# A change to a kernel

A Trainium2 kernel in raw Bass. Each change is traced through the code before it is run; then its result is given, and at the end why.

## The inputs

From the reference program:

~~~python
D_MODEL = 2048
BATCH = 1
SEQ = 256
DEPTH = 1
CHUNK = 64
N_META = 16
Q_BLOCK = 128
EPS = 1e-6
D_SSM = D_MODEL // 2
SSM_GROUP = 16
N_SSM_GROUPS = D_SSM // SSM_GROUP
SSM_STATE = 64
DT_MIN = 1e-3
DT_MAX = 1e-1
MLA_HEADS = 8
QK_NOPE = 128
QK_ROPE = 64
V_HEAD = 128
Q_LORA = 512
KV_LORA = 256
D_ATTN = MLA_HEADS * V_HEAD
ROPE_BASE = 10000.0
D_MIX = D_SSM + D_ATTN
D_IN = D_SSM + Q_LORA + KV_LORA + QK_ROPE
D_FF = 5504
CONV_W = 3
_first_inputs = first_inputs
_narrow_inputs = first_inputs
DEPTH_2 = 2
HEAD_DIM = 128
N_MIXERS = 4
HEADS_PER_MIXER = D_MODEL // HEAD_DIM // N_MIXERS
GROUP_WIDTH = HEADS_PER_MIXER * HEAD_DIM
MIX_WIDTH = N_MIXERS * GROUP_WIDTH
ROPE_THETA = 500000.0
ROPE_FRACTION = 4
NSA_KV_WIDTH = HEAD_DIM
NSA_CMP_BLOCK = 32
NSA_CMP_STRIDE = 16
NSA_CMP_HIDDEN = 256
NSA_SLC_BLOCK = 64
NSA_TOPK = 16
NSA_LOCAL_BLOCKS = 2
NSA_WINDOW = 512
DIFF_QK_DIM = HEAD_DIM // 2
D_FF_2 = 5632
CONV_WIDTH = 3
NEG_INF = -1e30
FORCE_SCORE = 1e9
def setup_inputs(seed=0):
    out = dict(first_inputs(seed))
    for name, value in second_inputs(seed + 1).items():
        if name != "x":
            out[name + "_2"] = value
    return out
def setup_inputs(seed=0):
    import zlib
    import numpy as np
    out = dict(_drawn_inputs(seed))
    spreads = {}
    factors = {'lam_re': 3.229,
     'norm_mix_pre_2': 8.0,
     'norm_mix_post_2': 8.0,
     'norm_mlp_pre_2': 8.0,
     'norm_mlp_post_2': 8.0,
     'nsa_pe_k_2': 8.0,
     'nsa_pe_v_2': 8.0,
     'nsa_cmp_k1_2': 8.0,
     'nsa_cmp_k2_2': 8.0,
     'nsa_cmp_v1_2': 8.0,
     'nsa_cmp_v2_2': 7.11,
     'fox_forget_bias_2': 8.0,
     'diff_lambda_2': 8.0,
     'diff_norm_2': 64.0,
     'mlp_conv_b_2': 28.234}
    for name, (base, spread) in spreads.items():
        noise = np.random.default_rng([zlib.crc32(name.encode()), seed]).standard_normal(out[name].shape)
        drawn = base * np.exp(spread * noise) if base else spread * noise
        out[name] = jnp.asarray(drawn.astype(out[name].dtype))
    for name, factor in factors.items():
        out[name] = (out[name] * factor).astype(out[name].dtype)
    return out
~~~

## The kernel

This version passes the check below. Parts that the changes do not touch are left out, as marked.

~~~python
import math
from contextlib import ExitStack
import concourse.bass as bass
import numpy as np
from concourse import mybir
F32 = mybir.dt.float32
F32R = mybir.dt.float32r
ALU = mybir.AluOpType
ACT = mybir.ActivationFunctionType
P = 128
D = 2048
DC = D // P
# ... lines 13 to 15 left out
NEG = -1e30
# ... lines 17 to 24 left out
PAIRS = 32
# ... lines 26 to 37 left out
T2 = SEQ
# ... lines 39 to 53 left out
        at = [slots + h for h in range(halves)]
# ... lines 55 to 90 left out
    at = 0
# ... lines 92 to 100 left out
def front_plan():
    uses, banks = {}, 0
    for name, count, each in (("in", 15, 1), ("sums", 1, 1), ("q_b", 1, 4), ("sums", 1, 1), ("q_b", 2, 4), ("k_b", 1, 8), ("rstd_t", 1, 1),
                              ("rope", 1, 5), ("v_b", 1, 6)):
        first = sum(1 for n, _ in uses if n == name)
        for k in range(first, first + count):
# ... lines 107 to 118 left out
    at = 0
# ... lines 120 to 124 left out
                banks += 1
        at += np_
    return plan, uses, banks
PLAN1, USE1, USES1 = back_plan()
PLAN2, USE2, USES2 = mixer_plan()
# ... lines 130 to 136 stand in the diff
V1 = {}
_at = 0
for _name, _n in (("mix", 16), ("ffn", 16), ("final", 16), ("ssm", 8), ("attn", 8), ("q_a", 4), ("kv_a", 2),
                  ("d_skip", 8), ("b_glu", 8), ("conv0", 43), ("conv1", 43), ("conv2", 43), ("conv_b", 43)):
    V1[_name] = _at
    _at += _n
# ... lines 143 to 145 left out
for _name, _n in (("mix_pre", 16), ("mix_post", 16), ("mlp_pre", 16), ("mlp_post", 16), ("diff_norm", 1),
                  ("pe_k", 32), ("pe_v", 32), ("conv0", 88), ("conv1", 88), ("conv2", 88), ("conv_b", 88),
                  ("forget", 4), ("lam", 4), ("lam_init", 1), ("one_less_init", 1), ("carry", 16)):
    V2[_name] = _at
    _at += _n
NV2 = _at
C1 = dict(ident=0, ones=128, shift=256, rot=640, cos=768, sin=768 + T1, mask1=768 + 2 * T1,
          mask2=768 + 2 * T1 + KEYS1[1])
# ... lines 154 to 160 stand in the diff
    _at += _n
NC2 = _at
HEAD = 256
assert all(table["ident"] == 0 and table["ones"] == 128 for table in (C1, C2))
TWO_PI = 2 * math.pi
# ... lines 166 to 181 left out
    def at(self, name, shape, offset, dtype=F32):
        self.serial += 1
        return self.nc.alloc_sbuf_tensor_at(f"{name}_{self.serial}", shape, dtype, offset=self.base + offset)
R_RAW = 0
R_WHI = R_RAW + RAW * TILE * 4
R_X = R_WHI + RAW * TILE * 4
CH = T1 * 4
R_XN = R_X + 16 * CH
# ... lines 190 to 196 stand in the diff
def build(nc, ins, outs, dbg=None, upto=None):
    ctx = ExitStack()
    with ctx:
        b = Builder(nc, ctx)
        assert R_S + 24000 < R_END, (R_S, R_END)
        sem = lambda n: ctx.enter_context(nc.semaphore(n))
# ... lines 203 to 206 left out
        bank_free = sem("bank_free")
# ... lines 208 to 214 left out
        A = [ctx.enter_context(nc.psum_tensor(f"att{s}", [P, 512], F32)) for s in range(4)]
        stream = ins["stream"]
        class Phase:
            def __init__(self, name):
                self.name = name
            def __enter__(self):
                self.ctx = ExitStack()
                self.sems = []
                self.block = self.ctx.enter_context(nc.Block())
# ... lines 224 to 247 left out
        def cst(name, n):
            at = cur["map"][name]
            return c0[:, at:at + n] if at < HEAD else cur["c"][:, at - HEAD:at - HEAD + n]
# ... lines 251 to 261 left out
        by_cos_ = b.at("rope_a", [P, 2, T1], R_XN)
        by_sin_ = b.at("rope_b", [P, 2, T1], R_XN + 2 * CH)
# ... lines 264 to 298 left out
        assert (NC1 * 4 + 31) // 32 * 32 + 256 + 4 * CH <= R_C_SIZE
        tab = b.at("rotation_table", [P, 2, PAIRS, J1], R_X)
# ... lines 301 to 317 left out
        masks1 = lambda i, nq, nk: cst(("mask2", "mask1", "mask2")[i], nk)[0:nq]
        windows = (0, 128, T1 - 128)
        turn = lambda a, j, h, w: trig[:, a, 3 + j, 16 * h:16 * h + 16].unsqueeze(2).to_broadcast([P, 16, w])
        def rotations(eng, h, tmp, part, level, spans, first=0, last=len(SPANS)):
            cos, sin = (tab[:, a, 16 * h:16 * h + 16, :] for a in range(2))
            if first == 0:
                eng.memset(cos[:, :, 0:1], 1.0)
                eng.memset(sin[:, :, 0:1], 0.0).then_inc(level, 1)
            for i in range(first, last):
                j, k, o, w = spans[i]
                eng.wait_ge(level, i + 1)
                eng.tensor_tensor(cos[:, :, k:k + w], cos[:, :, o:o + w], turn(0, j, h, w), ALU.mult)
                eng.tensor_tensor(tmp[:, 0, :, 0:w], sin[:, :, o:o + w], turn(1, j, h, w), ALU.mult)
                eng.tensor_tensor(sin[:, :, k:k + w], cos[:, :, o:o + w], turn(1, j, h, w), ALU.mult)
                eng.tensor_tensor(tmp[:, 1, :, 0:w], sin[:, :, o:o + w], turn(0, j, h, w), ALU.mult).then_inc(part, 1)
                eng.wait_ge(part, i + 1)
                eng.tensor_tensor(cos[:, :, k:k + w], cos[:, :, k:k + w], tmp[:, 0, :, 0:w], ALU.subtract)
                eng.tensor_tensor(sin[:, :, k:k + w], sin[:, :, k:k + w], tmp[:, 1, :, 0:w], ALU.add).then_inc(level, 1)
# ... lines 336 to 344 left out
        with Phase("front") as ph:
# ... lines 346 to 350 left out
            (x_high, x_low, x_squared, x_summed, rooted, inverted, l_squared, l_added, l_summed, l_high, l_low, made, by_cos,
             swapped, by_sin) = (ph.sem(k) for k in (
                 "x_high", "x_low", "x_squared", "x_summed", "rooted", "inverted", "l_squared", "l_added", "l_summed", "l_high",
# ... lines 354 to 358 left out
            (scored, masked, maxed, expd, inv, normed, p_turned, copied, valued, taken, reloaded) = (ph.sem(k) for k in (
# ... lines 360 to 367 left out
            ident = lambda k: cst("ident", 128)[0:k, 0:k]
# ... lines 369 to 371 left out
            def _(sp):
# ... lines 373 to 385 left out
                sp.dma_start(c1[:, 0:C1["rot"] - HEAD], ins["const1"][:, HEAD:C1["rot"]]).then_inc(c_in, 16)
# ... lines 387 to 397 left out
                sp.dma_start(c1[:, C1["rot"] - HEAD:NC1 - HEAD], ins["const1"][:, C1["rot"]:NC1]).then_inc(c_rest, 16)
# ... lines 399 to 408 left out
            def _(pool):
# ... lines 410 to 452 left out
                def back(c):
                    cos, sin = tab[:, 0, pair(c), :], tab[:, 1, pair(c), :]
# ... lines 455 to 471 left out
                for c in range(8):
                    if c == 6:
                        pool.wait_ge(made, 12)
                        pool.wait_ge(c_rest, 16)
                        for i in range(5):
# ... lines 477 to 480 left out
                            pool.tensor_tensor(by_cos_[:, i % 2, :], x, cst("cos", T1), ALU.mult).then_inc(by_cos, 1)
# ... lines 482 to 486 left out
            def _(pe):
# ... lines 488 to 495 left out
                def sum_x(c):
                    pe.wait_ge(x_paired, c + 1)
                    pe.matmul(A[0][:, 0:T1], cst("ones", 128), sq0[c // 4][:, 2 * c % 8, :], start=(c == 0), stop=(c == 7)).then_inc(x_summed, 1)
# ... lines 499 to 510 left out
                def turn_b(c):
                    if c == 0:
                        pe.wait_ge(rooted, 1)
# ... lines 514 to 607 left out
                for n in range(2, 15):
# ... lines 609 to 616 left out
                    if n == 14:
# ... lines 618 to 620 left out
                        pe.matmul(bank(use)[:, 0:T1], cst("ones", 128), sql[:, 0, :], start=True, stop=True).then_inc(l_summed, 1)
                    side(n)
                for i in range(3):
# ... lines 624 to 636 left out
                    if i == 0:
# ... lines 638 to 640 left out
                        pe.matmul(bank(use)[:, 0:T1], cst("ones", 128), sql[:, 0, :], start=True, stop=True).then_inc(l_summed, 1)
# ... lines 642 to 658 left out
                m.then_inc(swapped, 1)
                pe.wait_ge(c_rest, 16)
                for i in range(5):
                    use = USE0["rope", 0] + i
                    pe.wait_ge(bank_free, use - 3)
                    pe.matmul(bank(use)[:, 0:T1], cst("rot", 128), lat[:, 0, :] if i == 0 else qp[:, i - 1, :], start=True,
                              stop=True).then_inc(swapped, 1)
# ... lines 666 to 748 left out
                pe.wait_ge(by_sin, 10)
# ... lines 750 to 761 left out
            def _(act):
# ... lines 763 to 768 left out
                def root(std, bank_, dim):
                    act.activation(std, bank_[:, 0:T1], ACT.Sqrt, bias=eps[:, 0:1], scale=1.0 / dim).then_inc(rooted, 1)
# ... lines 771 to 931 left out
            def _(dve):
# ... lines 933 to 1021 left out
                def states(c):
                    flat = lambda x: x.rearrange("p q j -> p (q j)")
                    cos, sin = flat(tab[:, 0, pair(c), :]), flat(tab[:, 1, pair(c), :])
# ... lines 1025 to 1067 left out
                def invert(std, k):
                    dve.wait_ge(rooted, k)
# ... lines 1070 to 1132 left out
                dve.wait_ge(swapped, 1)
                dve.tensor_copy(rstd_t[:, 0:3], bank(USE0["rstd_t", 0])[:, 0:3]).then_inc(bank_free, 1)
                for i in range(5):
                    if i == 3:
                        side(18)
                    dve.wait_ge(swapped, i + 2)
                    dve.tensor_tensor(by_sin_[:, i % 2, :], bank(USE0["rope", 0] + i)[:, 0:T1], cst("sin", T1), ALU.mult).then_inc(by_sin, 1)
                    dve.wait_ge(by_sin, 2 * i + 1)
                    dve.wait_ge(by_cos, i + 1)
                    dve.tensor_tensor(kr[:, :] if i == 0 else qp[:, i - 1, :], by_cos_[:, i % 2, :], by_sin_[:, i % 2, :],
                                      ALU.add).then_inc(by_sin, 1)
                    dve.wait_ge(by_sin, 2 * i + 2)
# ... lines 1145 to 1168 left out
                def weigh(u):
# ... lines 1170 to 1173 left out
                    dve.reciprocal(r, st[0:nq, 2, u % 4:u % 4 + 1]).then_inc(inv, 1)
                    dve.wait_ge(inv, u + 1)
# ... lines 1176 to 1232 left out
        c2 = b.at("const2", [P, NC2 - HEAD], R_C + 4 * HEAD)
# ... lines 1234 to 1253 left out
        with Phase("back") as ph:
# ... lines 1255 to 1266 left out
            def _(sp):
                clear_old(sp)
                for n in range(b.issued, N1 + RAW):
                    if n == NB + 24 + RAW:
                        sp.dma_start(c2[:, :], ins["const2"][:, HEAD:NC2]).then_inc(c_loaded, 16)
                    if n == N1 - DC + 2 + RAW:
                        sp.wait_ge(conv, 2 * F1)
                        sp.wait_ge(ident, F1)
# ... lines 1275 to 1292 left out
            def _(pe):
# ... lines 1294 to 1307 left out
                def sum_s(c):
                    pe.wait_ge(squared, c + 1)
                    pe.matmul(A[0][:, 0:TK], cst("ones", 128), sq1[:, c % 4, :], start=(c == 0), stop=(c == 7)).then_inc(summed, 1)
# ... lines 1311 to 1319 left out
                pe.matmul(A[1][:, 0:TK], cst("ones", 128), sqa[:, 0, :], start=True, stop=True).then_inc(a_summed, 1)
# ... lines 1321 to 1334 left out
                for n in range(NB + 20, N1):
                    kind, k, wide = PLAN1[n - NB]
                    use = USE1[kind, k]
                    if kind == "up":
# ... lines 1339 to 1353 left out
                        if k == 0:
                            pe.wait_ge(x_added, DC - 1)
                            pe.matmul(A[2][:, 0:TK], cst("ones", 128), sqx1[:, :], start=True, stop=True).then_inc(x_summed, 1)
# ... lines 1357 to 1397 left out
            def _(act):
# ... lines 1399 to 1402 left out
                def root(std, bank_, after, count, dim, little=eps):
                    act.wait_ge(after, count)
                    act.activation(std, bank_[:, 0:TK], ACT.Sqrt, bias=little[:, 0:1], scale=1.0 / dim).then_inc(rooted, 1)
# ... lines 1406 to 1433 left out
                for n in range(NB + 20, N1):
# ... lines 1435 to 1440 left out
                    if kind == "up":
# ... lines 1442 to 1451 left out
                        else:
# ... lines 1453 to 1455 left out
                            act.activation(cg1[:, j % 2, :], ug[:, j % 2, TK - T2:TK], ACT.Identity, bias=gain("conv_b", j),
                                           scale=gain("conv2", j)).then_inc(ident, 1)
# ... lines 1458 to 1466 left out
            def _(dve):
# ... lines 1468 to 1476 left out
                def invert(std, count):
                    dve.wait_ge(rooted, count)
# ... lines 1479 to 1516 left out
                for n in range(NB + 20, N1):
                    kind, k, wide = PLAN1[n - NB]
                    use = USE1[kind, k]
                    if kind == "up":
# ... lines 1521 to 1538 left out
                        else:
# ... lines 1540 to 1548 left out
                            dve.wait_ge(ident, j + 1)
# ... lines 1550 to 1577 left out
        cur.update(c=c2, map=C2)
# ... lines 1579 to 1585 left out
        R_B = R_S + 12288
# ... lines 1587 to 1602 left out
        rope_a = b.at("rope_a2", [P, 2, T2], R_B)
        rope_b = b.at("rope_b2", [P, 2, T2], R_B + 2048)
# ... lines 1605 to 1638 left out
        def half_units():
            causal = lambda i: cst("causal", 256)[:, (1 - i) * P:256]
            key_tiles = lambda i: [(0, P), (P, P)][:i + 1]
            units = []
            for h in range(4):
                for i in range(2):
                    nk = (i + 1) * P
                    for j in range(2):
                        units.append(dict(scores=[(q4d[:, h, i * P:(i + 1) * P], (k4d0, k4d)[j][:, h, 0:nk], 0)], nk=nk,
                                          mask=causal(i), keys=key_tiles(i),
                                          values=[v4d[:, k, h * P:(h + 1) * P] for k in range(i + 1)],
                                          factor=None if j == 0 else lamb[:, 5:6], mixer=3, h=h, i=i,
                                          first=(j == 0), last=(j == 1)))
            for h in range(4):
                for i in range(2):
                    q = slice(i * P, (i + 1) * P)
                    nk = (i + 1) * P
                    units.append(dict(scores=[(q4a[:, h, q], kcmp[:, :], 0)], nk=CMPW, mask=cst("cmp", 32)[:, i * CMPW:(i + 1) * CMPW],
                                      keys=[(0, CMPW)], values=[vcmp[:, :]], factor=gates[:, i, 3 * h:3 * h + 1],
                                      valid=cst("cmp01", 32)[:, i * CMPW:i * CMPW + 1], mixer=0, h=h, i=i, first=True, last=False))
                    for j in range(2):
                        units.append(dict(scores=[(qr[:, h, q], kvs[:, j, 0:nk], 0)], nk=nk, mask=causal(i), keys=key_tiles(i),
                                          values=[tok[:, k, j * P:(j + 1) * P] for k in range(i + 1)],
                                          factor=gates[:, i, 3 * h + 1 + j:3 * h + 2 + j], mixer=0, h=h, i=i,
                                          first=False, last=(j == 1)))
            for h in range(4):
                for i in range(2):
                    nk = (i + 1) * P
                    scores = [(q4c[:, h, i * P:(i + 1) * P], k4c[:, h, 0:nk], 0)]
                    for k in range(i + 1):
                        scores.append((flog[:, 0, 4 * k + h:4 * k + h + 1].to_broadcast([P, P]),
                                       cst("tri_le", 256)[:, 0:nk - k * P], k * P))
                    units.append(dict(scores=scores, nk=nk, mask=causal(i), keys=key_tiles(i),
                                      values=[v4c[:, k, h * P:(h + 1) * P] for k in range(i + 1)], factor=None, mixer=2,
                                      h=h, i=i, first=True, last=True))
            group = -1
            for u in units:
                group += u["first"]
                u["group"] = group
            return units
        def layer(l):
# ... lines 1680 to 1686 left out
            first_of = {m: min(i for i, u in enumerate(units) if u["mixer"] == m) for m in (3, 0, 2)}
            rope_in = [q4a[:, c, :] for c in range(4)] + [kvs[:, 0, :], kvs[:, 1, :]]
            rope_to = [qr[:, c, :] for c in range(4)] + [kvs[:, 0, :], kvs[:, 1, :]]
            rope_after = [USE2["a", c] for c in range(4)] + [USE2["a", 6], USE2["a", 7]]
            for c in range(4):
# ... lines 1692 to 1698 stand in the diff
            u0 = U1 + l * USES2
            n_all = N1 + LAYERS * N2
            with Phase(f"layer{l}") as ph:
                (swapped, by_cos, by_sin, added, padded, summed, high, low, gated, fx, fe, fl_, lm, hidden, hidden_t,
                 hidden_hi, hidden_lo, scored, masked, expd, inv, normed, turned, copied, valued, taken_hi, taken, squared,
                 rms_sum, d_rooted, chain, d_high, d_low, part_done, z_scored, z_abs, z_log, z_plus, z_cut, z_masked, z_sum, z_arg,
                 z_weigh, z_value, z_high, z_low, y_squared, y_summed, rooted, inverted, scaled, joined, x_high, x_low,
                 x_squared, x_summed, r_turned, halves, u_copied, u_scaled, ident, conv, acted, hid_done, f_high, f_low, d_half,
                 halved, v_loaded, gathered, spread) = (ph.sem(k) for k in (
                     "swapped", "by_cos", "by_sin", "added", "padded", "summed", "high", "low", "gated", "fx", "fe", "fl", "lm",
                     "hidden", "hidden_t", "hidden_hi", "hidden_lo", "scored", "masked", "expd", "inv", "normed", "turned",
                     "copied", "valued", "taken_hi", "taken", "squared", "rms_sum", "d_rooted", "chain", "d_high", "d_low",
                     "part_done", "z_scored", "z_abs", "z_log", "z_plus", "z_cut", "z_masked", "z_sum", "z_arg", "z_weigh",
                     "z_value", "z_high", "z_low", "y_squared", "y_summed", "rooted", "inverted", "scaled", "joined", "x_high",
                     "x_low", "x_squared", "x_summed", "r_turned", "u_copied", "u_scaled", "ident", "conv", "acted", "hid_done",
                     "f_high", "f_low", "d_half", "halved", "v_loaded", "gathered", "spread", "halves"))
                slot = lambda n: (n0 + n) % RAW
                bank = lambda use: G[(u0 + use) % 4]
# ... lines 1717 to 1721 left out
                @ph.block.sync
# ... lines 1723 to 1733 left out
                @ph.block.gpsimd
                def _(pool):
# ... lines 1736 to 1741 left out
                    pool.memset(tbh[:, :, 512:BW].bitcast(F32), 0.0)
                    pool.memset(tbl[:, :, 512:BW].bitcast(F32), 0.0)
                    pool.memset(hidh[:, :, :].bitcast(F32), 0.0)
                    pool.memset(hidl[:, :, :].bitcast(F32), 0.0).then_inc(padded, 1)
                    for c in range(14):
# ... lines 1747 to 1759 stand in the diff
                @ph.block.tensor
                def _(pe):
                    def sum_y(e):
                        pe.wait_ge(gathered, (DC - 3) * (e + 1))
                        pe.matmul(A[0][:, 0:2], cst("ident", P), nought, start=True, stop=False, skip_group_check=True)
                        for h in range(2):
                            pe.matmul(A[0][:, h:h + 1], sq_sum[:, h * P:h * P + P], cst("ones", 1), start=False, stop=False,
                                      skip_group_check=True)
                        for i in (DC - 2, DC - 1):
                            pe.wait_ge(y_squared, DC * e + i + 1)
                            for h in range(2):
                                m = pe.matmul(A[0][:, h:h + 1], sq[:, i % 4, h * P:h * P + P], cst("ones", 1), start=False,
                                              stop=(i == DC - 1), skip_group_check=True)
                            m.then_inc(y_summed, 1)
                    def sum_x(c, e):
                        pe.wait_ge(x_squared, DC * e + c + 1)
                        pe.matmul(A[1][:, 0:T2], cst("ones", 128), sq_x[:, c % 8, :], start=(c == 0), stop=(c == DC - 1)).then_inc(x_summed, 1)
# ... lines 1777 to 1786 left out
                    def join(e):
# ... lines 1788 to 1792 left out
                        for i in range(2):
                            m = pe.matmul(A[2][:, i * P:i * P + P], root_t[:, i:i + 1].to_broadcast([P, P]), cst("ident", P), start=True, stop=True)
                        m.then_inc(spread, 1)
                        keep_warm(11, ready)
                        for i in range(2):
                            if (e, i) != (0, 1):
                                pe.wait_ge(w_lo, n0 + n + i + 1)
                            pe.wait_ge(bank_free, u0 + use + i - 3)
# ... lines 1801 to 1815 left out
                            if c:
                                sum_x(c - 1, e)
                        sum_x(DC - 1, e)
                    def turn_rstd():
                        pe.wait_ge(inverted, 2)
# ... lines 1821 to 1836 stand in the diff
                            pe.wait_ge(bank_free, u0 + USE2["cmp2", 0] + 1)
                        if u == first_of[2]:
                            pe.wait_ge(bank_free, u0 + USE2["cv", 0] + 2)
                            pe.wait_ge(fl_, 1)
                        if u >= 2:
# ... lines 1842 to 1846 left out
                    def turn(u):
# ... lines 1848 to 1851 left out
                        for j, (k0, kn) in enumerate(x["keys"]):
                            m = pe.transpose(A[2][0:kn, j * P:(j + 1) * P], Pr[:, u % 3, k0:k0 + kn], cst("ident", P))
                        m.then_inc(turned, 1)
                    def value(u):
                        x = units[u]
                        pe.wait_ge(copied, u + 1)
                        if x["first"] and x["group"] >= 1:
                            pe.wait_ge(taken, x["group"])
                        for j, (k0, kn) in enumerate(x["keys"]):
                            m = pe.matmul(A[3][:, 0:P], x["values"][j], PT[0:kn, u % 2, j * P:(j + 1) * P],
                                          start=(x["first"] and j == 0), stop=(x["last"] and j == len(x["keys"]) - 1))
                        m.then_inc(valued, 1)
                    def stick(q):
                        if q < 4:
                            h = q
                            if h == 0:
                                pe.wait_ge(bank_free, u0 + USE2["bv", 0] + 2)
# ... lines 1869 to 1872 left out
                        if 1 <= q < 5:
# ... lines 1874 to 1878 left out
                            pe.matmul(A[2][:, 0:256], cst("tri_ge", P), s[:, 0:256], start=True, stop=False, skip_group_check=True)
                            pe.matmul(A[2][:, 128:256], cst("ones", P), s[:, 256:STICK], start=False, stop=True, skip_group_check=True)
                            pe.matmul(A[2][:, 256:STICK], cst("tri_ge", P), s[:, 256:STICK], start=True, stop=True).then_inc(z_sum, 1)
# ... lines 1882 to 1885 left out
                                pe.wait_ge(z_low, h)
                            pe.matmul(A[3][:, 0:256], v4b[:, 0, h * P:(h + 1) * P], zmask[:, h % 2, 0:256], start=True, stop=False,
                                      skip_group_check=True)
                            pe.matmul(A[3][:, 128:256], v4b[:, 1, h * P:(h + 1) * P], zmask[:, h % 2, 256:STICK], start=False, stop=True,
                                      skip_group_check=True).then_inc(z_value, 1)
# ... lines 1891 to 1903 stand in the diff
                        if 2 <= s < U + 2:
                            turn(s - 2)
                        if 3 <= s < U + 3:
                            value(s - 3)
                        n = z - Z_NORM
                        if 1 <= n < 5:
# ... lines 1910 to 1912 left out
                            pe.matmul(A[n % 2][:, 0:T2], cst("ones", 128), sqd[:, n - 1, :], start=True, stop=True).then_inc(rms_sum, 1)
# ... lines 1914 to 1916 left out
                    def turn_hidden(a, use):
                        pe.wait_ge(hidden, a + 1)
                        pe.wait_ge(bank_free, u0 + use - 3)
                        for hc in range(2):
                            m = pe.transpose(bank(use)[:, hc * CMPW:(hc + 1) * CMPW], hidg[:, a, hc * P:(hc + 1) * P],
                                             cst("ident", CMPW)[0:CMPW])
                        m.then_inc(hidden_t, 1)
                    for n, (kind, k, wide, mid, end) in enumerate(PLAN2):
# ... lines 1925 to 1932 left out
                        if kind in "abcd":
                            pe.wait_ge(bank_free, u0 + use - 3)
# ... lines 1935 to 1943 left out
                        elif kind in ("at", "bv", "cv", "dv"):
                            cols, per, nk = (TOKW, 7, (7, 7, 2)[k]) if kind == "at" else (512, 4, 4)
                            if k == 0:
                                pe.wait_ge(bank_free, u0 + use - 2)
# ... lines 1948 to 1957 left out
                        elif kind == "cmp":
                            a, q = divmod(k, 4)
                            if q == 0:
                                pe.wait_ge(bank_free, u0 + use - 3)
# ... lines 1962 to 1971 left out
                        elif kind == "cmp2":
                            pe.wait_ge(bank_free, u0 + use - 3)
# ... lines 1974 to 1985 left out
                        elif kind == "w1":
                            pe.wait_ge(bank_free, u0 + use - 3)
# ... lines 1988 to 1996 left out
                        elif kind == "w2":
                            if k == 0:
                                pe.wait_ge(z_low, 4)
                            for e in range(4):
                                pe.wait_ge(bank_free, u0 + use + e - 3)
# ... lines 2002 to 2011 left out
                        elif kind == "up":
                            pe.wait_ge(bank_free, u0 + use - 3)
# ... lines 2014 to 2019 left out
                        elif kind == "dn":
                            p, c = divmod(k, DC)
                            np_ = PASSES2[p]
                            if c == 0:
                                for i in range(2):
                                    pe.wait_ge(w_hi, n0 + n + i + 1)
                                    pe.wait_ge(bank_free, u0 + use + i - 3)
# ... lines 2027 to 2037 left out
                            elif c >= 2:
                                pe.wait_ge(bank_free, u0 + use - 3)
# ... lines 2040 to 2050 left out
                @ph.block.scalar
                def _(act):
# ... lines 2053 to 2104 left out
                    def side(z):
                        if z is None:
                            return
                        if z == 4:
                            act.wait_ge(bank_free, u0 + USE2["at", 0] + 2)
# ... lines 2110 to 2142 left out
                    def root(std, sums, after, count):
                        act.wait_ge(after, count)
                        act.activation(std, sums, ACT.Sqrt, bias=eps[:, 0:1], scale=1.0 / D).then_inc(rooted, 1)
                    def square_y(c, e, free):
                        act.wait_ge(bank_free, u0 + free)
# ... lines 2148 to 2150 left out
                    def join(e):
                        if e == 0:
                            act.activation(root_t, A[0][:, 0:2], ACT.Sqrt, bias=eps[:, 0:1], scale=1.0 / D).then_inc(rooted, 1)
# ... lines 2154 to 2166 left out
                    def up(n, k):
# ... lines 2168 to 2182 left out
                        act.activation(dst, whole[:, k % 2, :], ACT.Identity, bias=gain("conv_b", col), scale=gain("conv2", col)).then_inc(ident, 1)
# ... lines 2184 to 2227 left out
                @ph.block.vector
                def _(dve):
                    def lo(n):
                        if n0 + n >= n_all:
                            return
                        wide = wide_of(n)
# ... lines 2234 to 2244 stand in the diff
                            h = (c - 6) // 2
                            dve.tensor_tensor(k4d0[0:64, h, :], rope_a[0:64, c % 2, :], rope_b[0:64, c % 2, :], ALU.add)
                            dve.tensor_tensor(k4d[64:128, h, :], rope_a[64:128, c % 2, :], rope_b[64:128, c % 2, :], ALU.add).then_inc(added, 1)
                        else:
                            dve.tensor_tensor(rope_to[c], rope_a[:, c % 2, :], rope_b[:, c % 2, :], ALU.add).then_inc(added, 1)
                    def blocks(a):
                        if a == 0:
                            dve.wait_ge(padded, 1)
                            dve.wait_ge(bank_free, u0 + USE2["a", 5] + 1)
# ... lines 2254 to 2267 left out
                    def forget():
                        dve.wait_ge(bank_free, u0 + USE2["at", 0] + 2)
# ... lines 2270 to 2293 left out
                    def weigh(u):
# ... lines 2295 to 2297 left out
                        dve.reciprocal(r, st[:, 2, u % 4:u % 4 + 1]).then_inc(inv, 1)
                        if x["factor"] is not None:
# ... lines 2300 to 2303 left out
                            dve.wait_ge(inv, at_recip[u] - 1)
                            dve.tensor_tensor(r, r, x["factor"], ALU.mult).then_inc(inv, 1)
                        dve.wait_ge(inv, at_recip[u])
# ... lines 2307 to 2327 left out
                    def stick(q):
                        if q < 4:
# ... lines 2330 to 2337 left out
                            dve.tensor_tensor(s, s, cst("past", STICK), ALU.mult).then_inc(z_cut, 1)
                            if h >= 2:
                                dve.wait_ge(z_value, h - 1)
                            dve.tensor_tensor(zmask[:, h % 2, :], z, cst("past_neg", STICK), ALU.add).then_inc(z_masked, 1)
# ... lines 2342 to 2346 left out
                        if 2 <= q < 6:
                            h = q - 2
                            dve.wait_ge(z_high, h + 1)
                            dve.tensor_tensor(fl2[:, 4 + h, :], A[3][:, 0:T2], fh2[:, 4 + h, :].bitcast(F32), ALU.subtract).then_inc(z_low, 1)
                    def side(z):
# ... lines 2352 to 2358 stand in the diff
                            forget()
# ... lines 2360 to 2366 stand in the diff
                        if 1 <= s < U + 1:
                            weigh(s - 1)
                        if 3 <= s < U + 3:
                            take(s - 3)
                        n = z - Z_NORM
# ... lines 2372 to 2395 left out
                    def invert(std, count):
                        dve.wait_ge(rooted, count)
# ... lines 2398 to 2421 left out
                    def up(n, k):
# ... lines 2423 to 2431 left out
                        dve.wait_ge(bank_free, u0 + use + 1)
# ... lines 2433 to 2441 left out
                        dve.wait_ge(ident, k + 1)
# ... lines 2443 to 2564 left out
        with Phase("store") as ph:
            rooted, inverted, spread, scaled, joined, own_scaled, own_joined, stored = (ph.sem(k) for k in (
# ... lines 2567 to 2571 left out
            def _(act):
                act.activation(root_t, A[0][:, 0:2], ACT.Sqrt, bias=eps[:, 0:1], scale=1.0 / D).then_inc(rooted, 1)
# ... lines 2574 to 2580 left out
            def _(dve):
                dve.wait_ge(rooted, 1)
# ... lines 2583 to 2595 left out
            @ph.block.gpsimd
# ... lines 2597 to 2600 left out
            @ph.block.sync
# ... lines 2602 to 2608 left out
def _pack(w, rows, cols):
    k = [w[r:r + P][:, cols] for r in rows]
    t = np.concatenate(k, axis=1)
    if t.shape[1] < TILE:
        t = np.concatenate([t, np.zeros((P, TILE - t.shape[1]), t.dtype)], axis=1)
    return t
def _cols(w, first, count, width=P, nk=DC):
    rows = [k * P for k in range(nk)]
    return [_pack(w, rows, slice(first + width * c, first + width * (c + 1))) for c in range(count)]
# ... lines 2618 to 2628 left out
def lay_out(x):
    first, second = [], []
    w = x["w_in"][0]
    first += _cols(w, 0, 8)
    first += [_pack(np.concatenate([w[:, 1792:1856]] * 2, axis=1), [k * P for k in range(DC)], slice(0, P))]
    first += _cols(w, 1024, 6)
    q = x["w_q_b"][0].reshape(512, 8, 192)
    q = np.concatenate([q[:, :, :128].reshape(512, 1024), q[:, :, 128:].reshape(512, 512)], axis=1)
    first += _cols(q, 0, 3, 512, 4)
    kv = x["w_kv_b"][0].reshape(256, 8, 256)
    kv = np.concatenate([kv[:, :, :128].reshape(256, 1024), kv[:, :, 128:].reshape(256, 1024)], axis=1)
    first += _cols(kv, 0, 2, 1024, 2)
    first += _cols(x["w_glu"][0], 0, 4, 256, 8)
    first += _cols(x["w_out"][0], 0, 16)
    first += _ffn(x["w_up"][0], x["w_down"][0], FF1, PASSES1)
    assert len(first) == N1
    for l in range(LAYERS):
        w = x["w_in_2"][l]
        t = []
        token = np.concatenate([w[:, 896:1024], w[:, 1152:1280], w[:, 1280:1292], w[:, 4364:4368]], axis=1)
# ... lines 2649 to 2658 left out
        t.append(_pack(np.concatenate([x["nsa_cmp_k2_2"][l], x["nsa_cmp_v2_2"][l]], axis=1), [0, P], slice(0, 256)))
# ... lines 2660 to 2664 left out
        for c in range(0, DC, 4):
            t.append(np.concatenate([o[r * P:r * P + P, (c + e) * P:(c + e) * P + P] for e in range(4) for r in range(4, 8)], axis=1))
# ... lines 2667 to 2669 left out
    stream = np.stack(first + second)
    h = np.concatenate([x["meta_tokens"], x["x"][0]], axis=0)
    out = {"stream": stream, "hT": np.ascontiguousarray(h.T.reshape(DC, P, T1).transpose(1, 0, 2)).reshape(P, DC * T1)}
    out["vec1"] = np.concatenate([_vec(x[k][0] if x[k].ndim == 2 else x[k]) for k in
# ... lines 2674 to 2685 left out
    out["s5"] = np.concatenate(s5, axis=1)
    vec2 = []
    for l in range(LAYERS):
# ... lines 2689 to 2700 left out
        vec2.append(np.concatenate(v, axis=1))
# ... lines 2702 to 2707 left out
def _swap(block, half):
    r = np.zeros((P, P), np.float32)
    for b0 in range(0, P, block):
        for i in range(half):
            r[b0 + i + half, b0 + i] = -1.0
            r[b0 + i, b0 + i + half] = 1.0
    return r
def _tables(positions, inv, block):
    ang = (positions[:, None].astype(np.float32) * inv[None, :].astype(np.float32)).astype(np.float32)
    cos, sin = np.ones((P, len(positions)), np.float32), np.zeros((P, len(positions)), np.float32)
    half = len(inv)
    for b0 in range(0, P, block):
        for k in (0, half):
            cos[b0 + k:b0 + k + half] = np.cos(ang).T
            sin[b0 + k:b0 + k + half] = np.sin(ang).T
    return cos, sin
def constants():
    f = np.float32
    eye, ones = np.eye(P, dtype=f), np.ones((P, P), f)
    pos = np.arange(T1)
    chunk = np.where(pos < META, 0, 1 + (pos - META) // 64)
    inv = (f(1.0) / (f(10000.0) ** (np.arange(0, ROPE1, 2, dtype=f) / f(ROPE1)))).astype(f)
    cos, sin = _tables(pos, inv, 64)
    masks = []
    for (q0, nq), nk in list(zip(QT1, KEYS1))[1:]:
        m = np.zeros((P, nk), f)
        m[:nq] = np.where(chunk[None, :nk] <= chunk[q0:q0 + nq, None], 0, NEG)
        masks.append(m)
    shift = [np.kron(np.eye(2, dtype=f), np.eye(64, k=16 * (3 - s), dtype=f)) for s in range(3)]
    c1 = np.concatenate([eye, ones, *shift, _swap(64, 32), cos, sin, *masks], axis=1)
    assert c1.shape[1] == NC1
    pos = np.arange(T2)
    i, j = np.arange(P)[:, None], np.arange(P)[None, :]
# ... lines 2741 to 2747 stand in the diff
    past = np.concatenate([(i < j).astype(f), ones, (i < j).astype(f)], axis=1)
    past_neg = np.where(past > 0, 0, NEG).astype(f)
    ends = np.arange(CMPW) * 16 + 31
# ... lines 2751 to 2757 stand in the diff
_SHAPES = dict(stream=(N1 + LAYERS * N2, P, TILE), hT=(P, DC * T1), vec1=(P, NV1), s5=(P, 96 + 2560),
               vec2=(LAYERS + 1, P, NV2), const1=(P, NC1), const2=(P, NC2))
def kernel(**inputs):
    import concourse.bacc as bacc
    from concourse.bass_utils import run_bass_kernel_spmd
# ... lines 2763 to 2774 left out
~~~

## The check

Each version is built for the chip and then run in the instruction-level simulator with its race detector on. The run must end, and the outputs must be finite and agree with the reference within bounds. A version can fail by a data race, a semaphore race, a deadlock, NaN or inf, wrong values, a read of memory that it has not written, or a refusal by the build. The simulator fills memory that was never written with NaN and refuses most reads of bytes that still belong to an earlier tile.

## Change 1, to the kernel above

~~~diff
--- before.py
+++ after.py
@@ -130,7 +130,9 @@
 N2 = len(PLAN2)
 NM2 = PLAN2.index(("up", 0, TILE, None, None))
 FIRST2 = (0, NM2)
-Z_ROPE = 16
+Z_ROPE = 14
+SWAP_H = [*range(16, 32), *range(16)]
+SWAP_D = [*range(8, 16), *range(8), *range(16, 32)]
 Z_UNIT = 24
 Z_NORM = 74
 Z_STICK = 81
@@ -154,7 +156,7 @@
 NC1 = 768 + 2 * T1 + KEYS1[1] + KEYS1[2]
 C2 = {}
 _at = 0
-for _name, _n in (("ident", 128), ("ones", 128), ("rot_h", 128), ("rot_d", 128), ("cos_h", 256), ("sin_h", 256),
+for _name, _n in (("ident", 128), ("ones", 128), ("cos_h", 256), ("sin_h", 256),
                   ("cos_d", 256), ("sin_d", 256), ("causal", 256), ("tri_ge", 128), ("tri_le", 256),
                   ("past", 384), ("past_neg", 384), ("cmp", 32), ("cmp01", 2 * 16)):
     C2[_name] = _at
@@ -190,7 +192,7 @@
 R_F = R_XN + 32 * CH
 R_Y = R_F + 32 * CH
 R_C = R_Y + 16 * CH
-R_C_SIZE = NC2 * 4 + 64
+R_C_SIZE = (NC2 + 2 * P) * 4 + 64
 R_V = R_C + (R_C_SIZE + 31) // 32 * 32
 R_S = R_V + (max(NV1, NV2) * 4 + 31) // 32 * 32
 R_END = 212864
@@ -1692,7 +1694,7 @@
                 rope_in += [q4d[:, c, :], k4d[:, c, :]]
                 rope_to += [q4d[:, c, :], k4d[:, c, :]]
                 rope_after += [USE2["d", c], USE2["d", 4 + c]]
-            rope_of = lambda c: ("rot_h", "cos_h", "sin_h") if c < 6 else ("rot_d", "cos_d", "sin_d")
+            rope_of = lambda c: ("cos_h", "sin_h") if c < 6 else ("cos_d", "sin_d")
             W1_CHUNKS = (0, 1, 2, 3, 8, 9, 10, 11, 12, 13, 14, 15)
             win = lambda e: slice(e * P, (e + 1) * P)
             n0 = N1 + l * N2
@@ -1747,13 +1749,15 @@
                         pool.wait_ge(bank_free, u0 + rope_after[c] + 1)
                         if c >= 2:
                             pool.wait_ge(added, c - 1)
-                        pool.tensor_tensor(rope_a[:, c % 2, :], rope_in[c], cst(rope_of(c)[1], T2), ALU.mult).then_inc(by_cos, 1)
+                        pool.tensor_tensor(rope_a[:, c % 2, :], rope_in[c], cst(rope_of(c)[0], T2), ALU.mult).then_inc(by_cos, 1)
+                        pool.wait_ge(swapped, c + 1)
+                        pool.tensor_tensor(rope_b[:, c % 2, :], rope_b[:, c % 2, :], cst(rope_of(c)[1], T2), ALU.mult).then_inc(by_sin, 1)
                         if c == 5:
-                            pool.wait_ge(by_cos, 6)
+                            pool.wait_ge(by_sin, 6)
                             pool.memset(k4d0[64:128, :, :], 0.0).then_inc(halves, 1)
                             pool.wait_ge(halves, 1)
                     pool.wait_ge(added, 14)
-                    pool.wait_ge(by_cos, 14)
+                    pool.wait_ge(by_sin, 14)
                     pool.memset(k4d[0:64, :, :], 0.0).then_inc(halves, 1)
                     pool.wait_ge(halves, 2)
                     join(1)
@@ -1821,16 +1825,10 @@
                         for i in range(2):
                             m = pe.matmul(A[3][:, i:i + 1], rstd_x[0:1, i * P:(i + 1) * P], cst("ones", 1)[0:1], start=True, stop=True)
                         m.then_inc(r_turned, 1)
-                    def turn_rope(c):
-                        if c < 2:
-                            pe.wait_ge(rooted, 2)
-                        pe.wait_ge(bank_free, u0 + rope_after[c] + 1)
-                        if c >= 2:
-                            pe.wait_ge(by_sin, c - 1)
-                        pe.matmul(A[c % 2][:, 0:T2], cst(rope_of(c)[0], 128), rope_in[c], start=True, stop=True).then_inc(swapped, 1)
                     def scores(u):
                         x = units[u]
                         if u == first_of[3]:
+                            pe.wait_ge(rooted, 2)
                             pe.wait_ge(bank_free, u0 + USE2["dv", 0] + 2)
                             pe.wait_ge(halves, 2)
                         if u == first_of[0]:
@@ -1891,13 +1889,9 @@
                     def side(z):
                         if z is None:
                             return
-                        if z < 6:
-                            turn_rope(z)
                         if z == 8:
                             pe.wait_ge(lm, 1)
                             pe.matmul(A[2][:, 0:2], cst("ones", 128), lamb[:, 0:2], start=True, stop=True).then_inc(lm, 1)
-                        if Z_ROPE <= z < Z_ROPE + 8:
-                            turn_rope(z - Z_ROPE + 6)
                         s = z - Z_UNIT
                         if 0 <= s < U:
                             scores(s)
@@ -2234,11 +2228,12 @@
                         dve.wait_ge(w_hi, n0 + n + 1)
                         dve.tensor_tensor(wlo[:, slot(n), 0:wide], raw[:, slot(n), 0:wide],
                                           whi[:, slot(n), 0:wide].bitcast(F32), ALU.subtract).then_inc(w_lo, 1)
-                    def turn_rope(c):
-                        dve.wait_ge(swapped, c + 1)
+                    def swap_rope(c):
+                        dve.wait_ge(bank_free, u0 + rope_after[c] + 1)
                         if c >= 2:
                             dve.wait_ge(added, c - 1)
-                        dve.tensor_tensor(rope_b[:, c % 2, :], A[c % 2][:, 0:T2], cst(rope_of(c)[2], T2), ALU.mult).then_inc(by_sin, 1)
+                        dve.stream_shuffle(rope_b[:, c % 2, :], rope_in[c], SWAP_H if c < 6 else SWAP_D).then_inc(swapped, 1)
+                    def add_rope(c):
                         dve.wait_ge(by_sin, c + 1)
                         dve.wait_ge(by_cos, c + 1)
                         if c >= 6 and c % 2:
@@ -2352,7 +2347,9 @@
                         if z is None:
                             return
                         if z < 6:
-                            turn_rope(z)
+                            swap_rope(z)
+                        if 1 <= z < 7:
+                            add_rope(z - 1)
                         if z in (0, 2):
                             blocks(z // 2)
                         if z == 5:
@@ -2360,7 +2357,9 @@
                         if z == 9:
                             forget_end()
                         if Z_ROPE <= z < Z_ROPE + 8:
-                            turn_rope(z - Z_ROPE + 6)
+                            swap_rope(z - Z_ROPE + 6)
+                        if Z_ROPE + 1 <= z < Z_ROPE + 9:
+                            add_rope(z - Z_ROPE + 5)
                         s = z - Z_UNIT
                         if 0 <= s < U:
                             mask(s)
@@ -2741,7 +2740,9 @@
     tab = []
     for rot, block in ((32, 128), (16, 64)):
         inv = (f(500000.0) ** (-np.arange(0, rot, 2, dtype=f) / f(rot))).astype(f)
-        tab += _tables(pos, inv, block)
+        cos, sin = _tables(pos, inv, block)
+        first = (np.arange(P) % block < rot // 2)[:, None]
+        tab += [cos, np.where(first, -sin, sin)]
     causal = np.concatenate([np.zeros((P, P), f), np.where(j <= i, 0, NEG).astype(f)], axis=1)
     tri_ge = (i >= j).astype(f)
     tri_le = np.concatenate([(i <= j).astype(f), ones], axis=1)
@@ -2751,7 +2752,7 @@
     valid = np.stack([(ends[None, :] <= (t0 + i)) & (np.arange(CMPW)[None, :] < NCMP) for t0 in (0, P)], axis=1)
     cmp_neg = np.where(valid, 0, NEG).astype(f).reshape(P, 32)
     cmp_neg.reshape(P, 2, CMPW)[:, :, NCMP] = 3 * NEG
-    c2 = np.concatenate([eye, ones, _swap(128, 16), _swap(64, 8), *tab, causal, tri_ge, tri_le, past, past_neg, cmp_neg,
+    c2 = np.concatenate([eye, ones, *tab, causal, tri_ge, tri_le, past, past_neg, cmp_neg,
                          valid.astype(f).reshape(P, 32)], axis=1)
     assert c2.shape[1] == NC2
     return c1, c2
~~~

### Trace

**Step 1. Hunks.**
- `Z_ROPE` goes from 16 to 14. The 32-entry lists `SWAP_H` and `SWAP_D` appear.
- `rot_h` and `rot_d` leave `C2`, so `NC2` shrinks by 256.
- `R_C_SIZE` gains `2 * P` words.
- `rope_of` returns two names.
- Pool multiplies `rope_b` by sine in place after `swapped` and increments `by_sin`. Its `by_cos` waits before the memsets become `by_sin` waits.
- PE loses `turn_rope` (banks A[0], A[1]). `rooted >= 2` moves to the first `scores`.
- DVE gets `swap_rope` (shuffle `rope_in` into `rope_b`) and `add_rope`, one side later.
- `constants()` puts the sign into the sine tables and drops two `_swap` blocks.

**Step 2. Constants and space.** The new name order is ident, ones, cos_h, sin_h, cos_d, sin_d, causal. The new concatenation is `[eye, ones, *tab, causal, ...]`, and `tab += [cos, np.where(first, -sin, sin)]` runs for H and then D. The orders agree and `assert c2.shape[1] == NC2` holds. `R_C_SIZE` was NC2_old*4+64. It is now (NC2_old-256+256)*4+64, the same number, so `R_V`, `R_S` and the front assertion keep their values. `_swap(64, 32)` in `c1` still has its function.

**Step 3. Are sign and permutation right?** `_swap` sets `r[b0+i+half, b0+i] = -1` and `r[b0+i, b0+i+half] = 1`. With lhsT.T @ rhs, row b0+i receives -x[b0+i+half] and row b0+i+half receives +x[b0+i].
- H has block 128 and half 16. `SWAP_H` sends 0..15 to 16..31 and back. `first` is p%128 < 16, so rows 0..15 get -sin and rows 16..31 get +sin.
- D has block 64 and half 8. `SWAP_D` exchanges 0..7 with 8..15, and `first` is p%64 < 8.

Both lists are their own inverses, so the direction of the mask does not matter. In H, quadrants 1 to 3 are also swapped, but `_tables` leaves sine 0 on rows 32..127. In D, rows 32..63 are swapped with sine 0, and rows 64..79 form the second block. Finite values times zero add nothing. `first` is [P,1] and broadcasts over 256 columns in float32. The values match.

**Step 4. Is the shuffle legal?** It has one input [128,256], one output of the same shape, and a 32-entry mask. The Trainium skill describes the vector engine's shuffle as a 32-way permutation, and every exchange here stays inside a 32-partition group. Pool's new multiply has both operands in SBUF (`rope_b` and `cst`), so it touches no PSUM. Whether every `rope_in` tile is plain F32 is not printed. Pool already reads each of them into F32 `rope_a` without a bitcast, and PE paired them with an F32 constant.

**Step 5. The handshake, first trips.**
- z=0: DVE waits for `bank_free` of a0, shuffles into `rope_b[0]`, and `swapped` becomes 1. Pool c=0 writes `rope_a[0]` (`by_cos` 1), waits `swapped >= 1`, multiplies (`by_sin` 1).
- z=1: DVE shuffles c=1 into `rope_b[1]`, then `add_rope(0)` waits `by_sin >= 1` and `by_cos >= 1`; `added` becomes 1.
- z=2: `swap_rope(2)` waits `added >= 1`, so the add that read `rope_b[0]` has finished. Pool c=2 waits the same before `rope_a[0]`.

The in-place product is ordered on both sides, by `swapped` before and `by_sin` after.

**Step 6. Middle and last trips.**
- z=5: shuffle c=5 and add(4). z=6: add(5), since `1 <= z < 7`; `added` is 6. Pool at c=5 waits `by_sin >= 6`, its own sixth product, which needs only `swapped` 6 from z=5. No cycle arises.
- z=14: shuffle c=6 waits `added >= 5`, already met.
- z=15: shuffle c=7, then add(15-14+5=6).
- z=21: shuffle c=13 waits `added >= 12`; add(11) at z=20 gave 12. Then add(12).
- z=22: add(13), and `added` is 14.

Both half-open ranges cover eight values with no gap.

**Step 7. In-place destinations.** `kvs`, `q4d` and `k4d` are both source and destination. add(c) writes after `by_cos` (Pool's read finished) and `by_sin`, which follows `swapped` (the shuffle's read finished). PE no longer reads these tiles for rope. The final `k4d[0:64]` memset follows `added >= 14`, behind which stand every shuffle and product. The c=5 memset touches `k4d0[64:128]`, while odd adds write `k4d0[0:64]`. Replacing `by_cos` 6 with `by_sin` 6 leaves Pool's sixth cosine product without a direct wait, but that product touches neither the memset rows nor, as far as printed, shared bytes. add(5) still waits for it.

**Step 8. Waits that left with PE's block.** `rooted >= 2` protected A[0] and A[1] from overwrite while the scalar engine took the roots. The first score now carries it. Between z=0 and z=24 the printed PE sides write only A[2] (z=8), so no A[0] or A[1] write precedes it. Scores also relied on rope results: `halves >= 2` remains, and Pool reaches 2 only after `added >= 14`, so `qr`, `kvs`, `q4d`, `k4d` and `k4d0` are complete. PE's lost `by_sin` waits also gave it DVE progress past z=8. The same `halves` chain gives it progress through z=22 before the first `turn` writes A[2] at z=26.

**Step 9. Can DVE's new `bank_free` wait hang?** DVE now waits for d0 at z=14, d4 at z=15 and d7 at z=21, two sides earlier than PE's old waits. A hang needs a d tile whose matmul or evacuation depends on DVE work issued after that side. The `mid` and `end` numbers of `PLAN2` and the evacuation lines are left out, so this cannot be closed from print. Sides 0 to 5 keep their positions; there DVE formerly waited on `swapped`, which PE posted after the same `bank_free` counts, so that dependence is unchanged. At z=24 the scores need dv0+2, so the d and dv tiles fall before it. The d sides remain the open point.

**Step 10. Early write of `rope_b`?** DVE now writes it after `bank_free` of a0, without going through PE's `rooted >= 2`. Its neighbour `rope_a` is written by Pool under the same condition. Other users of R_B+2048 are left out; nothing printed overlaps.

**Step 11. Weighing.** Permutation, signs, layout, buffer rotation and PSUM reuse all close. The riskiest new access is Pool's in-place product on `rope_b`, closed by `pool.wait_ge(swapped, c + 1)` before it, and by `by_sin` and `added` after it. What remains is a possible deadlock from the earlier `Z_ROPE`, resting on unseen plan numbers, and an unseen alias of `rope_b`. A pass is forecast.

Verdict before the run: it passes the check (chance of passing: 78 in 100).

### Result

The version passed the check. It also gave the right result on a Trainium2 chip.

## Why change 1 passed

A near version failed with a data race:

~~~text
RaceCondition: Serialization hazard (Pool instruction with Q7 core 4 writing SBUF partitions 64-79 then Pool instruction with Q7 core 0 writing SBUF partitions 64-79): the earlier instruction is Pool instruction #254 and engine Pool is only synchronized with Pool instructions through #253 when the current instruction issues; two Q7 cores both reading, or both writing, the same 16 SBUF partitions at the same time can corrupt data and hang the Pool engine (seen on trn2 hardware). Make the Pool engine wait for the earlier instruction's completion before it issues the current one.
Earlier instruction:
[cut]
~~~

From that version to this one:

~~~diff
--- before.py
+++ after.py
@@ -1754,9 +1754,9 @@
                         pool.tensor_tensor(rope_b[:, c % 2, :], rope_b[:, c % 2, :], cst(rope_of(c)[1], T2), ALU.mult).then_inc(by_sin, 1)
                         if c == 5:
-                            pool.wait_ge(by_cos, 6)
+                            pool.wait_ge(by_sin, 6)
                             pool.memset(k4d0[64:128, :, :], 0.0).then_inc(halves, 1)
                             pool.wait_ge(halves, 1)
                     pool.wait_ge(added, 14)
-                    pool.wait_ge(by_cos, 14)
+                    pool.wait_ge(by_sin, 14)
                     pool.memset(k4d[0:64, :, :], 0.0).then_inc(halves, 1)
                     pool.wait_ge(halves, 2)
~~~

The break-prone place is Pool's new in-place sine product, which now stands directly before the `c == 5` memset. The product spans all 128 partitions from start 0, so core 4 serves 64-79. `pool.memset(k4d0[64:128, :, :], 0.0)` starts at partition 64, so core 0 serves 64-79. By the message, two cores writing the same 16 partitions at once is a hazard. It names partitions rather than shared bytes, so writing `rope_b` and `k4d0` separately is no defence. The GPSIMD page agrees that consecutive Pool instructions are no barrier between cores.

The near version waited `by_cos` 6, which the sixth cosine product posts; the sine product follows it. That fits "Pool instruction #254" unsynchronised and "through #253" covered. The message is cut, but core 0 on partitions 64-79 needs an operand that starts at partition 64, which of the two memsets only this one has, and only the sixth sine product lies between `by_cos` 6 and it, so the pair is the sixth sine product and this memset. `pool.wait_ge(by_sin, 6)` waits for the last Pool write. In the original kernel the cosine product was the last one in the loop body, so `by_cos` 6 sufficed there.

At the second memset, `k4d[0:64, :, :]` starts at partition 0, giving the same core map, and `added` 14 already follows `by_sin` 14 through DVE. The change there is therefore probably not what cleared the message. The data handshake holds by `swapped`, `by_sin` and `added`.

The trace in hindsight. The forecast was right, with the real risk only half closed. Steps 5 and 6 decided the data handshake soundly. Step 7 noticed the `by_sin` 6 wait but judged it by shared bytes and missed the core overlap. Its "that product touches neither the memset rows" is false: the cosine product writes partitions 0 to 127, so 64 to 127 too; cores 4 to 7 write them before their shares of the sine product, which `by_sin` 6 covers. Step 3's "rows 32..63 are swapped" is false: `SWAP_D` exchanges 32..47 and leaves 48..63 in place, both with sine 0. Steps 9 and 10 rested on left-out plan and alias lines; step 4 left the `rope_in` types open. The pass settles these for the simulated build, and the separate chip run gave the right result.

To carry over. When a Pool instruction is added before one whose operand starts at another partition, and both write (or both read) some of the same 16 partitions, check that Pool waits for the earlier instruction's completion, even if no bytes are shared.
